# A change to a kernel

A Trainium2 kernel in Tile for eight cores. Each change is traced through the code before it is run; then its result is given, and at the end why.

## The inputs

From the reference program:

~~~python
D_MODEL = 1024
BATCH = 1
SEQ = 2048
DEPTH = 1
CHUNK = 64
HEAD_DIM = 64
CONV_GROUPS = 8
CONV_DIM = CONV_GROUPS * HEAD_DIM
RWKV_HEADS = 8
RWKV_DIM = RWKV_HEADS * HEAD_DIM
MIX_DIM = CONV_DIM + RWKV_DIM
CONV_K = 3
DECAY_RANK = 64
ICLR_RANK = 64
GATE_RANK = 160
D_FF = 2816
RWKV_COLS = 3 * RWKV_DIM + DECAY_RANK + ICLR_RANK + GATE_RANK
IN_COLS = 3 * CONV_DIM + RWKV_COLS
RMS_EPS = 1e-6
GN_EPS = HEAD_DIM * 1e-5
kernel_name = 'hybrid_shortconv_rwkv7_convffn_block'
_drawn_inputs = setup_float32
def setup_float32(seed: int = 0) -> dict:
    key = jax.random.key(0)
    ks = iter(jax.random.split(key, 32))
    nrm = lambda shape, s: jax.random.normal(next(ks), shape, jnp.float32) * s
    L = DEPTH
    return {
        'x': jax.random.normal(next(ks), (BATCH, SEQ, D_MODEL), jnp.float32),
        'pre_mix_g': 1.0 + nrm((L, D_MODEL), 0.02),
        'w_in': nrm((L, D_MODEL, IN_COLS), D_MODEL ** -0.5),
        'conv_a_w': nrm((L, CONV_K, CONV_DIM), 0.5),
        'shift_mu': jax.random.uniform(next(ks), (L, RWKV_COLS), jnp.float32),
        'w0': jax.random.uniform(next(ks), (L, RWKV_DIM), jnp.float32, -6.0, 0.0),
        'w2': nrm((L, DECAY_RANK, RWKV_DIM), 0.1),
        'a0': nrm((L, RWKV_DIM), 0.1),
        'a2': nrm((L, ICLR_RANK, RWKV_DIM), ICLR_RANK ** -0.5),
        'g2': nrm((L, GATE_RANK, RWKV_DIM), GATE_RANK ** -0.5),
        'k_k': 0.85 + nrm((L, RWKV_DIM), 0.02),
        'k_a': 1.0 + nrm((L, RWKV_DIM), 0.02),
        'r_k': nrm((L, RWKV_HEADS, HEAD_DIM), 0.1),
        'lnx_w': 1.0 + nrm((L, RWKV_DIM), 0.02),
        'lnx_b': nrm((L, RWKV_DIM), 0.01),
        'w_out': nrm((L, MIX_DIM, D_MODEL), MIX_DIM ** -0.5),
        'post_mix_g': 1.0 + nrm((L, D_MODEL), 0.02),
        'pre_ffn_g': 1.0 + nrm((L, D_MODEL), 0.02),
        'w_up': nrm((L, D_MODEL, 2 * D_FF), D_MODEL ** -0.5),
        'ffn_conv_w': nrm((L, CONV_K, 2 * D_FF), 0.5),
        'ffn_conv_b': nrm((L, 2 * D_FF), 0.01),
        'w_down': nrm((L, D_FF, D_MODEL), D_FF ** -0.5),
        'post_ffn_g': 1.0 + nrm((L, D_MODEL), 0.02),
    }
def setup_float32(seed=0):
    import zlib
    import numpy as np
    out = dict(_drawn_inputs(seed))
    spreads = {}
    factors = {'w2': 3.252,
     'a0': 3.448,
     'k_k': 15.791,
     'k_a': 5.65,
     'lnx_w': 6.178,
     'lnx_b': 29.639,
     'post_mix_g': 3.467,
     'pre_ffn_g': 3.44,
     'ffn_conv_b': 5.976,
     'post_ffn_g': 17.191}
    for name, (base, spread) in spreads.items():
        noise = np.random.default_rng([zlib.crc32(name.encode()), seed]).standard_normal(out[name].shape)
        drawn = base * np.exp(spread * noise) if base else spread * noise
        out[name] = __import__('jax').numpy.asarray(drawn.astype(out[name].dtype))
    for name, factor in factors.items():
        out[name] = (out[name] * factor).astype(out[name].dtype)
    return out
def setup_inputs():
    return {k: jnp.asarray(v).astype(jnp.bfloat16) for k, v in setup_float32(0).items()}
~~~

## The kernel

This version passes the check below. Parts that the changes do not touch are left out, as marked.

~~~python
import numpy as np
import ml_dtypes
import concourse.bass as bass
from concourse import mybir
from concourse.replica_groups import get_cc_xor_peer_info
BF = mybir.dt.bfloat16
F32 = mybir.dt.float32
ACT = mybir.ActivationFunctionType
ALU = mybir.AluOpType
NCORE = 8
TOK = 256
NIN = 260
NM = 258
LN2 = 0.6931471805599453
def input_shard_spec():
    return {}
C_ID, C_IST, C_CST, C_BON, C_MA, C_MR, C_MP, C_SC, C_ONE, C_END = (
    0, 128, 192, 256, 384, 448, 512, 576, 832, 960)
def _consts():
    c = np.zeros((128, C_END), np.float32)
    c[:, C_ID:C_ID + 128] = np.eye(128)
    i64 = np.eye(64)
# ... lines 23 to 34 left out
def _pidtab():
    tb = np.zeros((8, 128, 17), np.float32)
    for p in range(8):
        tb[p, :, 0] = float(p > 0)
        tb[p, :, 1 + p] = 1.0
        if p > 0:
            tb[p, :, 9 + p - 1] = 1.0
    return tb.reshape(8 * 128, 17)
def kernel(tc, ins, outs):
    nc = tc.nc
    out = outs[0]
    V, S, G, P = nc.vector, nc.scalar, nc.gpsimd, nc.tensor
    cst_d = nc.inline_tensor(_consts(), name="cst_tab")
    pid_d = nc.inline_tensor(_pidtab(), name="pid_tab")
    def mm(o, l, r, start=True, stop=True):
        return P.matmul(o, l, r, start=start, stop=stop, skip_group_check=True)
    def bc(ap, n):
        return ap.unsqueeze(2).to_broadcast(list(ap.shape) + [n])
# ... lines 53 to 58 left out
    A = mid.enter_context(tc.sbuf_pool(name="A", bufs=1))
# ... lines 60 to 64 left out
    x_tm = [A0.tile([128, 1024], BF, name=f"x_tm{i}") for i in range(2)]
    x_h = A0.tile([4, 1024], BF, name="x_h")
    pm = pers.tile([128, 17], F32, name="pm")
    cst = pers.tile([128, C_END], BF, name="cst")
    par1 = pers.tile([128, 128], BF, name="par1")
    par = pers.tile([128, 128], BF, name="par")
    V.memset(par1[:], 0.0)
    V.memset(par[:], 0.0)
    first = S.preload_act_table_set("natural_log_exp_and_others")
# ... lines 74 to 84 left out
    w2p = pers.tile([128, 512], BF, name="w2p")
    a2p = pers.tile([128, 512], BF, name="a2p")
    g2a = pers.tile([128, 512], BF, name="g2a")
    g2b = pers.tile([32, 512], BF, name="g2b")
    V.memset(w2p[64:128, :], 0.0)
    V.memset(a2p[0:64, :], 0.0)
    def prow(eng, t, base, row, name, src, n):
        eng.dma_start(out=t[row:row + n, :], in_=src.rearrange("(n p) -> n p", p=128))
        off[name] = base + row
# ... lines 94 to 103 left out
    def wload(src, shape, pool=wpool, tag="w", bufs=8):
        t = pool.tile([128, 4096], BF, name="wslot", tag=tag, bufs=bufs)
        n = shape[0] * shape[1]
        v = t[:, 0:n].rearrange("p (a b) -> p a b", b=shape[1])
        nc.sync.dma_start(out=v, in_=src)
        return v
    w_in = ins["w_in"][0].rearrange("(k p) c -> p k c", p=128)
    WL = wload(w_in[:, :, 3072:3360], (8, 288))
# ... lines 112 to 119 left out
    def late(src):
        t = wpool.tile([128, 4096], BF, name="wslot", tag="w", bufs=8)
        v = t[:].rearrange("p (a b) -> p a b", b=512)
        wgate.append((v, src))
        return v
    WgB = late(w_in[:, :, 0:512])
# ... lines 126 to 128 left out
    WO = [late(w_o[:, :, i * 512:(i + 1) * 512]) for i in range(2)]
    ident = cst[:, C_ID:C_ID + 128]
    ist = cst[:, C_IST:C_IST + 64]
    censt = cst[:, C_CST:C_CST + 64]
    bones = cst[:, C_BON:C_BON + 128]
    ones = cst[:, C_ONE:C_ONE + 128]
    pf = pers.tile([128, 80], F32, name="pf")
    pd = pers.tile([128, 64], F32, name="pd")
    fc = pers.tile([128, 176], F32, name="fc")
    xT = pers.tile([128, 8, NM], BF, name="xT")
    yT = pers.tile([128, 8, NM], BF, name="yT")
    every = pers.tile([128, 8, 528], BF, name="every")
    mine = pers.tile([128, 528], BF, name="mine")
    ohI = pers.tile([128, 16, 64], BF, name="ohI")
    def PF(name, i):
        return pf[:, off[name] + i:off[name] + i + 1]
    def pm_tile(name="mmp"):
        return psA.tile([128, 512], F32, name=name, tag="ps", bufs=8)
    def pw_tile(name="wkp"):
        return psA.tile([128, 512], F32, name=name, tag="ps", bufs=8)
    xnT = A.tile([128, 8, NIN], BF, name="xnT")
    rkb = A.tile([128, 4, 128], BF, name="rkb")
    sqs = A0.tile([128, 1024], BF, name="sqs")
    xn = [A0.tile([128, 1024], BF, name=f"xn{i}") for i in range(2)]
    xm = A0.tile([4, 1024], BF, name="xm")
    eps_r = pers.tile([128, 1], F32, name="eps_r")
    V.memset(eps_r[:], 1e-6)
    def AF(*args, **kw):
        with tc.issue_after(first.ins):
            return S.activation(*args, **kw)
    pt = psA.tile([128, 32], BF, name="pt", tag="ps", bufs=8)
    P.transpose(pt[:], par1[0:32, :], ident[0:32, 0:32])
    V.tensor_copy(pf[:, 0:32], pt[:])
    mu0 = off["mu"]
    V.tensor_scalar(xm[:], x_h[:], pm[0:4, 0:1], None, ALU.mult)
    tph = psA.tile([128, 8, 4], BF, name="tph", tag="ps", bufs=8)
    for k in range(8):
        P.transpose(tph[:, k, :], xm[:, k * 128:(k + 1) * 128], ident[0:4, 0:4])
    xhT = A0.tile([128, 8, 4], F32, name="xhT")
    V.tensor_copy(xhT[:], tph[:])
    xhq = A0.tile([128, 8, 4], BF, name="xhq")
    V.tensor_tensor(xhq[:], xhT[:], xhT[:], ALU.mult)
    psh = pw_tile()
    for k in range(8):
        mm(psh[:, 0:4], ones, xhq[:, k, :], k == 0, k == 7)
    rh = A0.tile([128, 8], F32, name="rh")
    with tc.manual_schedule(engines={mybir.EngineType.Activation}):
        for i in range(2):
            s1 = A0.tile([128, 4], F32, name=f"s1_{i}")
            AF(sqs[:], x_tm[i][:], ACT.Square, scale=1.0 / 32, accum_out=s1[:, 0:1])
            AF(s1[:, 1:2], s1[:, 0:1], ACT.Ln, bias=eps_r[:])
            AF(s1[:, 2:3], s1[:, 1:2], ACT.Exp, scale=-0.5)
            V.tensor_scalar(xn[i][:], x_tm[i][:], s1[:, 2:3], None, ALU.mult)
        AF(rh[:, 0:4], psh[:, 0:4], ACT.Ln, scale=1.0 / 1024, bias=eps_r[:])
        rmsx = AF(rh[:, 4:8], rh[:, 0:4], ACT.Exp, scale=-0.5)
        tload = S.preload_act_table_set("sigmoid_and_others")
    V.tensor_copy(xT[:, :, 0:2], xhT[:, :, 2:4])
    V.tensor_tensor(xhT[:], xhT[:], bc(pf[:, 0:8], 4), ALU.mult)
    V.tensor_tensor(xnT[:, :, 0:4], xhT[:], rh[:, 4:8].unsqueeze(1).to_broadcast([128, 8, 4]), ALU.mult)
    V.tensor_scalar(pd[:, 0:15], pf[:, mu0:mu0 + 15], -1.0, 1.0, ALU.mult, ALU.add)
    def xT_part(i):
        for hf in range(2):
            tp = psA.tile([128, 4, 128], BF, name="tp", tag="ps", bufs=8)
            for k in range(4):
                kk_ = hf * 4 + k
                P.transpose(tp[:, k, :], x_tm[i][:, kk_ * 128:(kk_ + 1) * 128], ident)
            V.tensor_copy(xT[:, hf * 4:hf * 4 + 4, 2 + i * 128:130 + i * 128], tp[:])
    def xnT_part(i):
        for hf in range(2):
            tp = psA.tile([128, 4, 128], BF, name="tp", tag="ps", bufs=8)
            for k in range(4):
                kk_ = hf * 4 + k
                P.transpose(tp[:, k, :], xn[i][:, kk_ * 128:(kk_ + 1) * 128], ident)
            V.tensor_tensor(xnT[:, hf * 4:hf * 4 + 4, 4 + i * 128:132 + i * 128], tp[:],
                            bc(pf[:, hf * 4:hf * 4 + 4], 128), ALU.mult)
# ... lines 204 to 210 left out
    def proj(w, c0, n):
        ps = pm_tile()
        for k in range(8):
            last = mm(ps[0:n, 0:NIN], w[:, k, c0:c0 + n], xnT[:, k, :], k == 0, k == 7)
        proj.last = last
        return ps
    def shifted(w, c0, n, mi, dst, dve=False):
        ps = proj(w, c0, n)
        t = A1.tile([128, NM], BF, name="sh", tag="sh", bufs=4)
        if dve:
            V.tensor_scalar(t[0:n, :], ps[0:n, 1:1 + NM], pf[0:n, mu0 + mi:mu0 + mi + 1], None, ALU.mult)
        else:
            S.activation(t[0:n, :], ps[0:n, 1:1 + NM], ACT.Copy, scale=pf[0:n, mu0 + mi:mu0 + mi + 1])
        V.scalar_tensor_tensor(dst, ps[0:n, 2:2 + NM], pd[0:n, mi:mi + 1], t[0:n, :], ALU.mult, ALU.add)
    tanhs = []
    def gate_act(fn, o, i_, **kw):
        with tc.issue_after(tload.ins):
            tanhs.append(S.activation(o, i_, fn, **kw))
    manual = contextlib.ExitStack()
    manual.enter_context(tc.manual_schedule(engines={mybir.EngineType.PE}))
    lo = A1.tile([128, NM], BF, name="lo")
    shifted(WL, 0, 128, 12, lo[:])
    gate_mm = proj.last
    gdq = [A1.tile([128, NM], BF, name="gdq0"), A1.tile([32, NM], BF, name="gdq1")]
# ... lines 235 to 238 left out
    sz = A1.tile([128, 4, TOK], F32, name="sz")
    sa = A1.tile([128, 4, NM], BF, name="sa")
    g = A.tile([128, 4, NM], BF, name="g")
    for i in range(4):
        ps = pw_tile()
        mm(ps[:, 0:NM], w2p[:, i * 128:(i + 1) * 128], lo[:])
        gate_act(ACT.Sigmoid, sz[:, i, :], ps[:, 2:NM], bias=PF("w0", i))
        ps = pw_tile()
        mm(ps[:, 0:NM], a2p[:, i * 128:(i + 1) * 128], lo[:])
        gate_act(ACT.Sigmoid, sa[:, i, :], ps[:, 0:NM], bias=PF("a0", i))
    for i in range(2):
        gate_act(ACT.Sigmoid, gdq[i][:], gdq[i][:])
# ... lines 251 to 254 left out
    def AE(*args, **kw):
        with tc.issue_after(lnexp.ins):
            return S.activation(*args, **kw)
    kkb = A.tile([128, 4, 128], BF, name="kkb")
    def params2():
        pt = psA.tile([128, 48], BF, name="pt", tag="ps", bufs=8)
        P.transpose(pt[:], par[0:48, :], ident[0:48, 0:48])
        V.tensor_copy(pf[:, 32:80], pt[:])
        V.tensor_tensor(pd[:, 32:36], pf[:, off["kk"]:off["kk"] + 4], pf[:, off["kk"]:off["kk"] + 4], ALU.mult)
        V.tensor_scalar(pd[:, 28:32], pf[:, off["ka"]:off["ka"] + 4], -1.0, 1.0, ALU.mult, ALU.add)
        for i in range(4):
            V.tensor_scalar(kkb[:, i, :], bones, pd[:, 32 + i:33 + i], None, ALU.mult)
    def params3():
        for i in range(4):
            V.tensor_scalar(rkb[:, i, :], bones, PF("rk", i), None, ALU.mult)
    r = A.tile([128, 4, NM], BF, name="r")
    k = A1.tile([128, 4, NM], BF, name="k")
    v = A.tile([128, 4, NM], BF, name="v")
    bbg = A.tile([128, 4, NM], BF, name="bbg")
    gE = A.tile([128, 4, 4], F32, name="gE")
    Yl = A.tile([128, 4, NM], BF, name="Yl")
    Rt = A.tile([128, 4, NM], BF, name="Rt")
    bias_rn = A.tile([128, 1], F32, name="brn")
    V.memset(bias_rn[:], 16 * LN2)
    HP = [dict() for _ in range(4)]
    j4 = lambda ap: ap.rearrange("p (j t) -> p j t", t=64)
    HB = [slice(0, 64), slice(64, 128)]
    def mb(c0, n):
        return cst[:, c0:c0 + n].unsqueeze(1).to_broadcast([128, 4, n])
    def t1(name, dt=BF, n=TOK, bufs=2):
        return A1.tile([128, n], dt, name=name, tag=name, bufs=bufs)
    DEC = 0.60653065971263342
    def proj_k(i):
        shifted(Wk, i * 128, 128, 4 + i, k[:, i, :], i < 2)
    def scan(i):
        c = t1("c", F32)
        V.tensor_tensor_scan(c[:], cst[:, C_SC:C_SC + 256], sz[:, i, :], 0.0, ALU.mult, ALU.add)
        c3 = j4(c[:])
        E1 = A1.tile([128, 4, 65], BF, name=f"E1_{i}")
        G.memset(E1[:, :, 0:1], 1.0)
        E3 = t1("E3", bufs=4)
        AE(E3[:], c[:], ACT.Exp, scale=DEC)
        AE(E1[:, :, 1:65], c3, ACT.Exp, scale=-DEC)
        AE(gE[:, i, :], c3[:, :, 63], ACT.Exp, scale=-DEC)
        dI = A1.tile([128, TOK], BF, name=f"dI{i}")
        gEb = bc(gE[:, i, :], 64)
        G.tensor_tensor(j4(dI[:]), ist.unsqueeze(1).to_broadcast([128, 4, 64]), gEb, ALU.mult)
        HP[i].update(E1=E1, E3=E3, dI=dI, gEb=gEb)
    def ksquare(i):
        ksq = t1("ksq")
        G.tensor_tensor(ksq[:], k[:, i, 2:NM], k[:, i, 2:NM], ALU.mult)
        HP[i]["ksq"] = ksq
    def prep_k(i):
        d = HP[i]
        E1, E3, gEb = d["E1"], d["E3"], d["gEb"]
        ps = pw_tile()
        mm(ps[:, 0:TOK], kkb[:, i, :], d["ksq"][:])
        ln = t1("ln", F32)
        V.tensor_scalar(ln[:], ps[:, 0:TOK], 1e-24, None, ALU.max)
        AE(ln[:], ln[:], ACT.Ln, scale=float(2.0 ** 32))
        rn = t1("rn")
        AE(rn[:], ln[:], ACT.Exp, scale=-0.5, bias=bias_rn[:])
        kn = t1("kn")
        V.scalar_tensor_tensor(kn[:], k[:, i, 2:NM], PF("kk", i), rn[:], ALU.mult, ALU.mult)
        AR = A.tile([128, 4, 2, 64], BF, name=f"AR{i}")
        Bf, Kf, Bg, Kg, kna = t1("Bf", bufs=4), t1("Kf", bufs=4), t1("Bg", bufs=4), t1("Kg", bufs=4), t1("kna")
        V.tensor_tensor(AR[:, :, 0, :], j4(kn[:]), E1[:, :, 0:64], ALU.mult)
        V.tensor_tensor(kna[:], kn[:], sa[:, i, 2:NM], ALU.mult)
        V.tensor_tensor(Bf[:], kna[:], E3[:], ALU.mult)
        k4 = t1("k4", n=NM, bufs=4)
        V.tensor_scalar(k4[:], sa[:, i, :], PF("ka", i), pd[:, 28 + i:29 + i], ALU.mult, ALU.add)
        V.tensor_tensor(k4[:], k4[:], k[:, i, :], ALU.mult)
        V.tensor_tensor(Kf[:], k4[:, 2:NM], E3[:], ALU.mult)
        G.tensor_tensor(j4(Bg[:]), j4(Bf[:]), gEb, ALU.mult)
        G.tensor_tensor(j4(Kg[:]), j4(Kf[:]), gEb, ALU.mult)
        d.update(AR=AR, Bf=Bf, Kf=Kf, Bg=Bg, Kg=Kg, k4=k4)
    def prep_r(i):
        d = HP[i]
        shifted(Wr, i * 128, 128, i, r[:, i, :])
        V.tensor_tensor(d["AR"][:, :, 1, :], j4(r[:, i, 2:NM]), d["E1"][:, :, 1:65], ALU.mult)
    def prep_v(i):
        shifted(Wv, i * 128, 128, 8 + i, v[:, i, :])
    def scores(i):
        d = HP[i]
        AR, Bf, Kf = d["AR"], d["Bf"], d["Kf"]
        QTB = A.tile([128, 4, 2, 64], BF, name=f"QTB{i}")
        MM_ = A.tile([128, 4, 2, 64], BF, name=f"MM{i}")
        PP = A1.tile([128, 4, 64], BF, name=f"PP{i}", bufs=2)
        QT = A1.tile([128, 4, 2, 64], BF, name=f"QT{i}", bufs=2)
        sq_, sp_, sm_ = pw_tile(), pw_tile(), pw_tile()
        q3 = sq_[:].rearrange("p (j q c) -> p j q c", j=4, c=64)
        m3 = sm_[:].rearrange("p (j q c) -> p j q c", j=4, c=64)
        s3 = sp_[:, 0:256].rearrange("p (j c) -> p j c", c=64)
        for j in range(4):
            for b in HB:
                t0 = j * 64
                mm(q3[b, j], Bf[b, t0:t0 + 64], AR[b, j])
                mm(s3[b, j], AR[b, j, 0, :], Bf[b, t0:t0 + 64])
        V.tensor_tensor(QTB[:].rearrange("p j q c -> p j (q c)"), sq_[:].rearrange("p (j n) -> p j n", j=4),
                        mb(C_MA, 128), ALU.mult)
        V.tensor_tensor(PP[:], s3, mb(C_MP, 64), ALU.mult)
        V.tensor_tensor(QT[:, :, 1, :], QTB[:, :, 0, :], mb(C_IST, 64), ALU.add)
        for j in range(4):
            for b in HB:
                t0 = j * 64
                mm(m3[b, j], Kf[b, t0:t0 + 64], AR[b, j])
        V.tensor_tensor(MM_[:].rearrange("p j q c -> p j (q c)"), sm_[:].rearrange("p (j n) -> p j n", j=4),
                        mb(C_MA, 128), ALU.mult)
        d.update(QTB=QTB, MM=MM_, PP=PP, QT=QT)
    def tokmaj(i):
        d = HP[i]
        AR, Bg, Kg, k4 = d["AR"], d["Bg"], d["Kg"], d["k4"]
        VB = A.tile([128, 2, 4, 64], BF, name=f"VB{i}")
        RX = A.tile([128, 3, 4, 64], BF, name=f"RX{i}")
        ps1, ps2 = pw_tile(), pw_tile()
        p1 = ps1[:].rearrange("p (q j c) -> p q j c", q=2, c=64)
        p2 = ps2[:].rearrange("p (q j c) -> p q j c", q=2, c=64)
        for j in range(4):
            for b in HB:
                t0 = j * 64
                mm(p1[b, 0, j, :], v[b, i, 2 + t0:66 + t0], censt[b, :])
                mm(p1[b, 1, j, :], Bg[b, t0:t0 + 64], ist[b, :])
        for j in range(4):
            for b in HB:
                t0 = j * 64
                mm(p2[b, 0, j, :], AR[b, j, 0, :], ist[b, :])
                mm(p2[b, 1, j, :], Kg[b, t0:t0 + 64], ist[b, :])
        S.copy(VB[:].rearrange("p q j c -> p (q j c)"), ps1[:])
        S.copy(RX[:, 1:3].rearrange("p q j c -> p (q j c)"), ps2[:])
        d.update(VB=VB, RX=RX)
    def bonus_a(i):
        rk = t1("rkk", n=NM)
        G.tensor_tensor(rk[:], r[:, i, :], HP[i]["k4"][:], ALU.mult)
        HP[i]["rkk"] = rk
    def bonus_b(i):
        ps = pw_tile()
        mm(ps[:, 0:NM], rkb[:, i, :], HP[i]["rkk"][:])
        bb = t1("bb", n=NM)
        V.tensor_tensor(bb[:], ps[:, 0:NM], v[:, i, :], ALU.mult)
        V.tensor_scalar(bb[:], bb[:], PF("lb", i), None, ALU.add)
        G.tensor_tensor(bbg[:, i, :], bb[:], g[:, i, :], ALU.mult)
        G.tensor_scalar(g[:, i, :], g[:, i, :], PF("lw", i), None, ALU.mult)
    def mv(i):
        d = HP[i]
        pv = pw_tile()
        pv3 = pv[:, 0:256].rearrange("p (j c) -> p j c", c=64)
        for j in range(4):
            for b in HB:
                mm(pv3[b, j], d["MM"][b, j, 0, :], d["VB"][b, 0, j, :])
        S.copy(d["RX"][:, 0], pv3)
    def level(i, lev):
        d = HP[i]
        QT, PP = d["QT"], d["PP"]
        l1 = pw_tile()
        l13 = l1[:].rearrange("p (j q c) -> p j q c", j=4, c=64)
        if lev < 5:
            l2 = pw_tile()
            l23 = l2[:, 0:256].rearrange("p (j c) -> p j c", c=64)
        if lev == 0:
            QTB = d["QTB"]
            for j in range(4):
                for b in HB:
                    mm(l13[b, j, 0, :], PP[b, j, :], QTB[b, j, 0, :])
                    mm(l23[b, j], QTB[b, j, 0, :], PP[b, j, :])
            PPn = A1.tile([128, 4, 64], BF, name=f"PP{i}", bufs=2)
            V.tensor_copy(PPn[:], l23)
            S.copy(QT[:, :, 0, :], l13[:, :, 0, :])
            d["PP"] = PPn
            return
        for j in range(4):
            for b in HB:
                if lev < 4:
                    mm(l13[b, j], PP[b, j, :], QT[b, j], True, False)
                else:
                    mm(l13[b, j, 1, :], PP[b, j, :], QT[b, j, 1, :], True, False)
                mm(l13[b, j, 1, :], ist[b, :], QT[b, j, 1, :], False, True)
                if lev < 5:
                    mm(l23[b, j], QT[b, j, 0, :], PP[b, j, :])
        QTn = A1.tile([128, 4, 2, 64], BF, name=f"QT{i}", bufs=2)
        if lev < 4:
            S.copy(QTn[:].rearrange("p j q c -> p (j q c)"), l1[:])
        else:
            (S.copy if i % 2 == 0 else V.tensor_copy)(QTn[:, :, 1, :], l13[:, :, 1, :])
        if lev < 5:
            PPn = A1.tile([128, 4, 64], BF, name=f"PP{i}", bufs=2)
            (V.tensor_copy if lev < 4 or i % 2 == 0 else S.copy)(PPn[:], l23)
            d["PP"] = PPn
        d["QT"] = QTn
    def fin_x(i):
        d = HP[i]
        QT, RX = d["QT"], d["RX"]
        xp = pw_tile()
        xp4 = xp[:].rearrange("p (j q c) -> p j q c", j=4, c=64)
        XW = A.tile([128, 4, 2, 64], BF, name=f"XW{i}")
        for j in range(4):
            for b in HB:
                mm(xp4[b, j], QT[b, j, 1, :], RX[b, 0:2, j, :])
        S.copy(XW[:].rearrange("p j q c -> p (j q c)"), xp[:])
        d["XW"] = XW
    def fin_g(i):
        d = HP[i]
        XW, VB, AR, QTB = d["XW"], d["VB"], d["AR"], d["QTB"]
        gp = pw_tile()
        gp3 = gp[:].rearrange("p (q j c) -> p q j c", q=2, c=64)
        GT = A.tile([128, 4, 64], BF, name=f"GT{i}")
        Re = A.tile([128, 4, 64], BF, name=f"Re{i}")
        for j in range(4):
            for b in HB:
                mm(gp3[b, 0, j], XW[b, j, 1, :], VB[b, 1, j, :])
                mm(gp3[b, 1, j], XW[b, j, 1, :], QTB[b, j, 1, :])
        V.tensor_tensor(GT[:], j4(d["dI"][:]), gp3[:, 0], ALU.subtract)
        V.tensor_tensor(Re[:], AR[:, :, 1, :], gp3[:, 1], ALU.subtract)
        d.update(GT=GT, Re=Re)
    fcr = [pers.tile([88, 128], BF, name=f"fcr{i}") for i in range(2)]
    fcw = ins["ffn_conv_w"][0].rearrange("k (n p) -> (k n) p", p=128)
    nc.sync.dma_start(out=fcr[0][:], in_=fcw[0:88, :])
    nc.sync.dma_start(out=fcr[1][0:44, :], in_=fcw[88:132, :])
    nc.sync.dma_start(out=fcr[1][44:88, :], in_=ins["ffn_conv_b"][0].rearrange("(n p) -> n p", p=128))
    gpb = pers.tile([128, 1024], BF, name="gpb")
    nc.sync.dma_start(out=gpb[:], in_=ins["post_ffn_g"][0:1, :].to_broadcast([128, 1024]))
    for v_, src in wgate:
        dma = nc.sync.dma_start(out=v_, in_=src)
        tc.add_manual_dep(dma.ins, gate_mm.ins.name, mybir.DependencyInfo(
            mybir.DependencyClass.Sync, mybir.DependencyReason.DATA), reason="conv weights behind the first projection")
    def gate(i):
        ps = pw_tile()
        mm(ps[:, 0:NM], g2a[:, i * 128:(i + 1) * 128], sgd[0][:], True, False)
        mm(ps[:, 0:NM], g2b[:, i * 128:(i + 1) * 128], sgd[1][:], False, True)
        S.copy(g[:, i, :], ps[:, 0:NM])
    proj_k(0)
    params2()
    ksquare(0)
    scan(0)
    proj_k(1)
    ksquare(1)
    scan(1)
    proj_k(2)
    prep_k(0)
    ksquare(2)
    scan(2)
    prep_r(0)
    prep_k(1)
    proj_k(3)
    ksquare(3)
    scan(3)
    prep_k(2)
    params3()
    prep_v(0)
    scores(0)
    prep_r(1)
    prep_k(3)
    tokmaj(0)
    scores(1)
    prep_v(1)
    mv(0)
    prep_r(2)
    tokmaj(1)
    scores(2)
    bonus_a(0)
    prep_v(2)
    mv(1)
    gate(0)
    prep_r(3)
    bonus_b(0)
    tokmaj(2)
    scores(3)
    bonus_a(1)
    gate(1)
    prep_v(3)
    mv(2)
    bonus_b(1)
    bonus_a(2)
    gate(2)
    level(0, 0)
    level(1, 0)
    tokmaj(3)
    gate(3)
    bonus_a(3)
    mv(3)
    bonus_b(2)
    bonus_b(3)
    level(2, 0)
    level(3, 0)
    V.tensor_tensor(ohI[:], bc(pm[:, 1:17], 64), ist.unsqueeze(1).to_broadcast([128, 16, 64]), ALU.mult)
    zer = A.tile([128, 512], BF, name="zer")
    V.memset(zer[:], 0.0)
    part = A.tile([128, 8, NM], BF, name="part")
    sqx = part
    for dt in range(8):
        G.tensor_tensor(sqx[:, dt, :], xT[:, dt, :], xT[:, dt, :], ALU.mult)
    cv = {}
    def conv_b(i):
        ps = proj(WgB, i * 128, 128)
        gB = A.tile([128, NIN], BF, name="gB", tag="gB", bufs=2)
        S.copy(gB[:], ps[:, 0:NIN])
        cv["gB"] = gB
    def conv_h(i):
        ps = proj(WhA, i * 128, 128)
        u = A.tile([128, NIN], BF, name="u", tag="u", bufs=2)
        V.tensor_tensor(u[:], ps[:, 0:NIN], cv["gB"][:], ALU.mult)
        t0 = A.tile([128, NM], BF, name="t0", tag="t0", bufs=1)
        t1_ = A.tile([128, NM], BF, name="t1", tag="t1", bufs=1)
        t2 = A.tile([128, NM], BF, name="t2", tag="t2", bufs=1)
        V.tensor_scalar(t0[:], u[:, 0:NM], PF("ca", i), None, ALU.mult)
        V.tensor_scalar(t1_[:], u[:, 1:1 + NM], PF("ca", 4 + i), None, ALU.mult)
        V.tensor_scalar(t2[:], u[:, 2:2 + NM], PF("ca", 8 + i), None, ALU.mult)
        V.tensor_tensor(t1_[:], t1_[:], t2[:], ALU.add)
        V.tensor_tensor(t0[:], t0[:], t1_[:], ALU.add)
        cv["t0"] = t0
    def conv_c(i):
        ps = proj(WgC, i * 128, 128)
        V.tensor_tensor(yT[:, i, :], ps[:, 2:2 + NM], cv["t0"][:], ALU.mult)
    def half_out(dt):
        ps = pm_tile()
        for e in range(4):
            mm(ps[:, 0:NM], WO[dt // 4][:, e, (dt % 4) * 128:(dt % 4 + 1) * 128], yT[:, e, :], e == 0, e == 3)
        S.copy(part[:, dt, :], ps[:, 0:NM])
    fillers = []
    for i in range(4):
        fillers += [(conv_b, i), (conv_h, i), (conv_c, i)]
    fillers += [(half_out, dt) for dt in range(8)]
    def fill(n):
        for _ in range(min(n, len(fillers))):
            f, i = fillers.pop(0)
            f(i)
    for lev in range(1, 6):
        for i in range(4):
            level(i, lev)
    for i in range(4):
        fin_x(i)
    fill(1)
    for i in range(4):
        fin_g(i)
    fill(1)
    mv_ = mine[:, 0:512].rearrange("p (q i c) -> p q i c", q=2, c=64)
    mh = mine[:, 512:528].rearrange("p (q i c) -> p q i c", q=2, c=2)
    Sst = {}
    for j in range(4):
        if j < 3:
            Sst[j] = [A.tile([128, 2, 128], BF, name=f"Sst{q}", bufs=3) for q in range(2)]
        prv = Sst.get(j - 1)
        for q in range(2):
            sp = pw_tile()
            sp3 = sp[:, 0:256].rearrange("p (i n) -> p i n", i=2)
            for e in range(2):
                i = 2 * q + e
                d = HP[i]
                for b in HB:
                    mm(sp3[b, e, 0:64], d["VB"][b, 1, j, :], d["XW"][b, j, 0, :], True, False)
# ... lines 604 to 606 left out
                    if j == 0:
                        mm(sp3[b, e, 64:128], d["GT"][b, j, :], ist[b, :])
                    elif j < 3:
                        mm(sp3[b, e, 64:128], d["GT"][b, j, :], prv[q][b, e, 64:128])
                    else:
                        mm(sp3[b, e, 64:128], prv[q][b, e, 64:128], d["GT"][b, j, :])
            cp = V.tensor_copy if q == 0 else S.copy
            if j < 3:
                cp(Sst[j][q][:], sp3)
            else:
                cp(mv_[:, 0, 2 * q:2 * q + 2], sp3[:, :, 64:128])
                cp(mv_[:, 1, 2 * q:2 * q + 2], sp3[:, :, 0:64])
        if j < 3:
            fill(1)
    def outputs(op3, j, c0):
        for i in range(4):
            d = HP[i]
            for b in HB:
                mm(op3[b, 0, i], d["XW"][b, j, 0, :], d["QTB"][b, j, 1, c0:], True, False)
                mm(op3[b, 0, i], d["VB"][b, 0, j, :], d["MM"][b, j, 1, c0:], False, j == 0)
                if j > 0:
                    mm(op3[b, 0, i], Sst[j - 1][i // 2][b, i % 2, 0:64], d["Re"][b, j, c0:], False, True)
                    mm(op3[b, 1, i], Sst[j - 1][i // 2][b, i % 2, 64:128], d["Re"][b, j, c0:])
    op = pw_tile()
    op3 = op[:, 0:16].rearrange("p (q i t) -> p q i t", q=2, t=2)
    outputs(op3, 3, 62)
# ... lines 633 to 638 left out
    for j in range(4):
        op = pw_tile()
        op3 = op[:].rearrange("p (q i t) -> p q i t", q=2, t=64)
        outputs(op3, j, 0)
        V.tensor_copy(Yl[:, :, 2 + j * 64:66 + j * 64], op3[:, 0])
        if j == 0:
            for i in range(4):
                G.tensor_copy(Rt[:, i, 2:66], HP[i]["Re"][:, 0, :])
        else:
            S.copy(Rt[:, :, 2 + j * 64:66 + j * 64], op3[:, 1])
    S0 = A.tile([128, NM], F32, name="S0")
    ps0 = pm_tile()
    for dt in range(8):
        mm(ps0[:, 0:NM], ones, sqx[:, dt, :], dt == 0, dt == 7)
    S.copy(S0[:], ps0[:, 0:NM])
    fill(len(fillers) - 9)
    for i in range(2):
        pt2 = psA.tile([128, 128], BF, name="pt2", tag="ps", bufs=8)
        P.transpose(pt2[:, 0:88], fcr[i][:], ident[0:88, 0:88])
        V.tensor_copy(fc[:, i * 88:(i + 1) * 88], pt2[:, 0:88])
    e1.close()
    e2 = contextlib.ExitStack()
    A2 = e2.enter_context(tc.sbuf_pool(name="A2", bufs=1, reuse_waits="tile"))
    eps_gn = A2.tile([128, 1], F32, name="eps_gn")
    V.memset(eps_gn[:], 64e-5)
    hal = A2.tile([128, 16], F32, name="hal")
    hb = A2.tile([128, 16], BF, name="hb")
    hm = A2.tile([128, 8, 16], F32, name="hm")
    ev = every[:, :, 0:512].rearrange("p r (q i c) -> p r q i c", q=2, c=64)
    sel = pw_tile("sel")
    mm(sel[:], zer[:, 0:128], zer[:], True, False)
    Sc = [ev[:, 0, 1, 2 * q:2 * q + 2] for q in range(2)]
    def select(n, Sc):
        for q in range(2):
            for b in HB:
                mm(sel[b, 128 * q:128 * q + 128], ohI[b, 1 + n, :], Sc[q][b], False, False)
                if n < 6:
                    mm(sel[b, 256 + 128 * q:384 + 128 * q], ohI[b, 9 + n, :], Sc[q][b], False, False)
    for n in range(1, 7):
        Sx = [A2.tile([128, 2, 64], BF, name=f"Sx{q}", bufs=3) for q in range(2)]
        for q in range(2):
            ps = pw_tile()
            p3 = ps[:, 0:128].rearrange("p (i c) -> p i c", c=64)
            for b in HB:
                mm(ps[b, 0:128], ist[b, :], ev[b, n, 1, 2 * q:2 * q + 2], True, False)
            for e in range(2):
                for b in HB:
                    mm(p3[b, e], ev[b, n, 0, 2 * q + e, :], Sc[q][b, e, :], False, True)
            (V.tensor_copy if q == 0 else S.copy)(Sx[q][:], p3)
        select(n - 1, Sc)
        fill(1)
        Sc = [t[:] for t in Sx]
    V.tensor_tensor(hm[:], every[:, :, 512:528], bc(pm[:, 9:17], 16), ALU.mult)
    V.tensor_reduce(hal[:], hm[:].rearrange("p r c -> p c r"), mybir.AxisListType.X, ALU.add)
    V.tensor_copy(hb[:], hal[:])
    V.tensor_copy(Yl[:, :, 0:2], hb[:, 8:16].rearrange("p (i c) -> p i c", c=2))
    select(6, Sc)
    SS = A2.tile([128, 2, 4, 64], BF, name="SS")
    V.tensor_copy(SS[:, 0].rearrange("p i c -> p (i c)"), sel[:, 0:256])
    S.copy(SS[:, 1].rearrange("p i c -> p (i c)"), sel[:, 256:512])
    fill(1)
    yps, ycs, ysqs = [], [], []
    for i in range(4):
        ps = pw_tile()
        mm(ps[:, 0:NM], ident, Yl[:, i, :], True, False)
        for b in HB:
            mm(ps[b, 2:NM], SS[b, 0, i, :], Rt[b, i, 2:NM], False, True)
            mm(ps[b, 0:2], SS[b, 1, i, :], hb[b, 2 * i:2 * i + 2], False, True)
        ysq = A2.tile([128, NM], BF, name="ysq", tag="ysq", bufs=4)
        S.activation(ysq[:], ps[:, 0:NM], ACT.Square)
        yc = A2.tile([128, NM], BF, name="yc", tag="yc", bufs=4)
        V.tensor_tensor(yc[:], ps[:, 0:NM], g[:, i, :], ALU.mult)
        ycs.append(yc)
        ysqs.append(ysq)
    fill(len(fillers))
    for i in range(4):
        yc = ycs[i]
        ps2 = pw_tile()
        mm(ps2[:, 0:NM], bones, ysqs[i][:])
        lnv = A2.tile([128, NM], F32, name="lnv", tag="lnv", bufs=4)
        AE(lnv[:], ps2[:, 0:NM], ACT.Ln, scale=1.0 / 64, bias=eps_gn[:])
        rs = A2.tile([128, NM], BF, name="rs", tag="rs", bufs=4)
        AE(rs[:], lnv[:], ACT.Exp, scale=-0.5)
        V.tensor_tensor(yc[:], yc[:], rs[:], ALU.mult)
        V.tensor_tensor(yT[:, 4 + i, :], yc[:], bbg[:, i, :], ALU.add)
    m_ = wpool.tile([128, 4096], BF, name="m_", tag="w")[:, 0:8 * NM].rearrange("p (k c) -> p k c", c=NM)
    w_up = ins["w_up"][0].rearrange("(k p) c -> p k c", p=128)
    WUg = {}
    WUu = {}
    def upload(q, d, o):
        n = 512 if q < 5 else 256
        d[q] = wload(w_up[:, :, o + q * 512:o + q * 512 + n], (8, n))
    for q in range(2):
        upload(q, WUg, 0)
        upload(q, WUu, 2816)
    mp = A2.tile([128, 8, NM], BF, name="mp")
    prefx = A2.tile([128, 8, NM], BF, name="prefx")
    for dt in range(8):
        V.tensor_scalar(prefx[:, dt, :], xT[:, dt, :], PF("pref", dt), None, ALU.mult)
    r1, r2 = yT[:, 4, :], yT[:, 5, :]
    us = [yT[:, i, :] for i in range(4)]
    evf = every[:].rearrange("p r f -> p (r f)")
    h = evf[:, 0:8 * NM].rearrange("p (k c) -> p k c", c=NM)
    hn = evf[:, 8 * NM:16 * NM].rearrange("p (k c) -> p k c", c=NM)
    sums = [pw_tile(f"sum{e}") for e in range(3)]
    owp = {}
    def outp(dt, es_):
        if dt not in owp:
            owp[dt] = pm_tile()
            mm(owp[dt][:, 0:NM], ident, part[:, dt, :], True, False)
        for e in es_:
            mm(owp[dt][:, 0:NM], WO[dt // 4][:, 4 + e, (dt % 4) * 128:(dt % 4 + 1) * 128], yT[:, 4 + e, :], False, e == 3)
    sq_t = {}
    def evac(dt):
        ps = owp.pop(dt)
        sq1 = A2.tile([128, NM], BF, name="sq1", bufs=3)
        sq2 = A2.tile([128, NM], BF, name="sq2", bufs=3)
        xm_ = A2.tile([128, NM], BF, name="xmm", bufs=3)
        S.activation(sq1[:], ps[:, 0:NM], ACT.Square)
        V.tensor_scalar(m_[:, dt, :], ps[:, 0:NM], PF("post", dt), None, ALU.mult)
        S.activation(sq2[:], m_[:, dt, :], ACT.Square)
        V.tensor_tensor(xm_[:], m_[:, dt, :], xT[:, dt, :], ALU.mult)
        V.tensor_scalar(mp[:, dt, :], m_[:, dt, :], PF("pref", dt), None, ALU.mult)
        sq_t[dt] = (sq1, sq2, xm_)
    def sumup(dt):
        for e in range(3):
            mm(sums[e][:, 0:NM], ones, sq_t[dt][e][:], dt == 0, dt == 7)
# ... lines 766 to 778 left out
    def rstd(src, name, rr):
        lnm = A2.tile([128, NM], F32, name="lnm" + name)
        AE(lnm[:], src, ACT.Ln, scale=1.0 / 1024, bias=eps_r[:])
        return AE(rr, lnm[:], ACT.Exp, scale=-0.5)
    def upmm_(ps, w, c0, src, k):
        mm(ps[:, 0:NM], w[:, k, c0:c0 + 128], src, k == 0, k == 7)
    rstd(sums[0][:, 0:NM], "a", r1)
    first4 = [pm_tile() for _ in range(4)]
    w_ = A2.tile([128, NM], F32, name="ssw")
    hps = {}
    def hpre(dt, E_):
        t = A2.tile([128, NM], BF, name="t", tag="t", bufs=3)
        E_.tensor_tensor(t[:], mp[:, dt, :], r1, ALU.mult)
        hp_ = A2.tile([128, NM], BF, name="hp", tag="hp", bufs=8)
        E_.tensor_tensor(hp_[:], t[:], prefx[:, dt, :], ALU.add)
        hps[dt] = hp_
# ... lines 795 to 822 left out
    B = es.enter_context(tc.sbuf_pool(name="B", bufs=1, reuse_waits="tile"))
    htm = B.tile([128, 2, 1024], BF, name="htm")
    gact = B.tile([128, 22, TOK], BF, name="gact")
    def conv(ps, fi):
        t0 = B.tile([128, TOK], F32, name="c0", tag="c0", bufs=4)
        S.activation(t0[:], ps[:, 2:NM], ACT.Identity, scale=fc[:, 88 + fi:89 + fi], bias=fc[:, 132 + fi:133 + fi])
        t1 = B.tile([128, TOK], F32, name="c1", tag="c1", bufs=4)
        V.scalar_tensor_tensor(t1[:], ps[:, 1:257], fc[:, 44 + fi:45 + fi], t0[:], ALU.mult, ALU.add)
        t2 = B.tile([128, TOK], BF, name="c2", tag="c2", bufs=6)
        V.scalar_tensor_tensor(t2[:], ps[:, 0:256], fc[:, fi:fi + 1], t1[:], ALU.mult, ALU.add)
        return t2
    DN = {}
# ... lines 835 to 840 left out
    def upmm(w, c0):
        ps = psB.tile([128, 512], F32, name="up", tag="up", bufs=8)
        for kq in range(8):
            mm(ps[:, 0:NM], w[:, kq, c0:c0 + 128], hn[:, kq, :], kq == 0, kq == 7)
        return ps
    for fi in range(22):
# ... lines 847 to 851 left out
        gl = B.tile([128, TOK], BF, name="gl", tag="gl", bufs=3)
        S.activation(gl[:], tg[:], ACT.Gelu_apprx_tanh)
        G.tensor_tensor(gact[:, fi, :], gl[:], tu[:], ALU.mult)
        if fi < 8:
            t = B.tile([128, NM], BF, name="hr", tag="hr", bufs=2)
# ... lines 857 to 863 left out
        if fi in (13, 15):
            i = (fi - 13) // 2
            tp = psB.tile([128, 8, 128], BF, name="tpb", tag="up", bufs=8)
# ... lines 867 to 869 left out
    negb = B.tile([128, 1], F32, name="negb")
    G.memset(negb[:], -0.5)
    fe = [wpool.tile([128, 4096], BF, name="fe", tag="w")[:].rearrange("p (r c) -> p r c", r=8) for _ in range(4)]
    for f_ in fe:
        G.memset(f_[:, 1:8, :], 0.0)
    oo = [B.tile([128, 512], BF, name=f"oo{q}") for q in range(4)]
    outv = out[0].rearrange("(r q p) c -> q p r c", q=2, p=128)
    hs = [slice(0, 512), slice(512, 1024)]
    with tc.collective(replica_groups=[list(range(8))], shared_outs=fe, sems=4) as cc:
        for i in range(2):
            pd_ = [psB.tile([128, 512], F32, name="dn", tag="up", bufs=8) for _ in range(2)]
            def down(hf, kq):
                mm(pd_[hf][:], gact[:, kq, i * 128:(i + 1) * 128], DN[kq // 4][:, kq % 4, hs[hf]], kq == 0, kq == 21)
# ... lines 883 to 889 left out
            junk = B.tile([128, 1024], BF, name="junk", tag="junk", bufs=1)
            sx = B.tile([128, 6], F32, name="sx", tag="sx", bufs=2)
            yg = B.tile([128, 1024], BF, name="yg", tag="yg", bufs=2)
# ... lines 893 to 901 left out
            t = B.tile([128, 512], BF, name="ot", tag="ot", bufs=2)
# ... lines 903 to 925 left out
~~~

## The check

Each version is built for the chip and then run in the instruction-level simulator with its race detector on. The run must end, and the outputs must be finite and agree with the reference within bounds. A version can fail by a data race, a semaphore race, a deadlock, NaN or inf, wrong values, a read of memory that it has not written, or a refusal by the build. The simulator fills memory that was never written with NaN and refuses most reads of bytes that still belong to an earlier tile. Tile gives a tile its slot at its first write; tiles of one tag take their slots in the order in which the code first writes them, while other ready work may be reordered; a deadlock over slots is found when the kernel is built.

## Change 1, to the kernel above

~~~diff
--- before.py
+++ after.py
@@ -266,7 +266,7 @@
             V.tensor_scalar(kkb[:, i, :], bones, pd[:, 32 + i:33 + i], None, ALU.mult)
     def params3():
         for i in range(4):
-            V.tensor_scalar(rkb[:, i, :], bones, PF("rk", i), None, ALU.mult)
+            behind(G.tensor_scalar(rkb[:, i, :], bones, PF("rk", i), None, ALU.mult), late_mm[0])
     r = A.tile([128, 4, NM], BF, name="r")
     k = A1.tile([128, 4, NM], BF, name="k")
     v = A.tile([128, 4, NM], BF, name="v")
@@ -302,11 +302,10 @@
         HP[i].update(E1=E1, E3=E3, dI=dI, gEb=gEb)
     def ksquare(i):
         ksq = t1("ksq")
-        G.tensor_tensor(ksq[:], k[:, i, 2:NM], k[:, i, 2:NM], ALU.mult)
+        V.tensor_tensor(ksq[:], k[:, i, 2:NM], k[:, i, 2:NM], ALU.mult)
         HP[i]["ksq"] = ksq
-    def prep_k(i):
-        d = HP[i]
-        E1, E3, gEb = d["E1"], d["E3"], d["gEb"]
+    def norm_k(i):
+        d = HP[i]
         ps = pw_tile()
         mm(ps[:, 0:TOK], kkb[:, i, :], d["ksq"][:])
         ln = t1("ln", F32)
@@ -314,6 +313,10 @@
         AE(ln[:], ln[:], ACT.Ln, scale=float(2.0 ** 32))
         rn = t1("rn")
         AE(rn[:], ln[:], ACT.Exp, scale=-0.5, bias=bias_rn[:])
+        d["rn"] = rn
+    def prep_k(i):
+        d = HP[i]
+        E1, E3, gEb, rn = d["E1"], d["E3"], d["gEb"], d["rn"]
         kn = t1("kn")
         V.scalar_tensor_tensor(kn[:], k[:, i, 2:NM], PF("kk", i), rn[:], ALU.mult, ALU.mult)
         AR = A.tile([128, 4, 2, 64], BF, name=f"AR{i}")
@@ -321,29 +324,31 @@
         V.tensor_tensor(AR[:, :, 0, :], j4(kn[:]), E1[:, :, 0:64], ALU.mult)
         V.tensor_tensor(kna[:], kn[:], sa[:, i, 2:NM], ALU.mult)
         V.tensor_tensor(Bf[:], kna[:], E3[:], ALU.mult)
+        V.tensor_tensor(AR[:, :, 1, :], j4(r[:, i, 2:NM]), E1[:, :, 1:65], ALU.mult)
+        G.tensor_tensor(j4(Bg[:]), j4(Bf[:]), gEb, ALU.mult)
+        d.update(AR=AR, Bf=Bf, Kf=Kf, Bg=Bg, Kg=Kg)
+    def prep_m(i):
+        d = HP[i]
+        E3, gEb, Kf, Kg = d["E3"], d["gEb"], d["Kf"], d["Kg"]
         k4 = t1("k4", n=NM, bufs=4)
-        V.tensor_scalar(k4[:], sa[:, i, :], PF("ka", i), pd[:, 28 + i:29 + i], ALU.mult, ALU.add)
+        S.activation(k4[:], sa[:, i, :], ACT.Identity, scale=PF("ka", i), bias=pd[:, 28 + i:29 + i])
         V.tensor_tensor(k4[:], k4[:], k[:, i, :], ALU.mult)
         V.tensor_tensor(Kf[:], k4[:, 2:NM], E3[:], ALU.mult)
-        G.tensor_tensor(j4(Bg[:]), j4(Bf[:]), gEb, ALU.mult)
         G.tensor_tensor(j4(Kg[:]), j4(Kf[:]), gEb, ALU.mult)
-        d.update(AR=AR, Bf=Bf, Kf=Kf, Bg=Bg, Kg=Kg, k4=k4)
+        d["k4"] = k4
     def prep_r(i):
         d = HP[i]
         shifted(Wr, i * 128, 128, i, r[:, i, :])
-        V.tensor_tensor(d["AR"][:, :, 1, :], j4(r[:, i, 2:NM]), d["E1"][:, :, 1:65], ALU.mult)
     def prep_v(i):
         shifted(Wv, i * 128, 128, 8 + i, v[:, i, :])
-    def scores(i):
-        d = HP[i]
-        AR, Bf, Kf = d["AR"], d["Bf"], d["Kf"]
+    def scores_a(i):
+        d = HP[i]
+        AR, Bf = d["AR"], d["Bf"]
         QTB = A.tile([128, 4, 2, 64], BF, name=f"QTB{i}")
-        MM_ = A.tile([128, 4, 2, 64], BF, name=f"MM{i}")
         PP = A1.tile([128, 4, 64], BF, name=f"PP{i}", bufs=2)
         QT = A1.tile([128, 4, 2, 64], BF, name=f"QT{i}", bufs=2)
-        sq_, sp_, sm_ = pw_tile(), pw_tile(), pw_tile()
+        sq_, sp_ = pw_tile(), pw_tile()
         q3 = sq_[:].rearrange("p (j q c) -> p j q c", j=4, c=64)
-        m3 = sm_[:].rearrange("p (j q c) -> p j q c", j=4, c=64)
         s3 = sp_[:, 0:256].rearrange("p (j c) -> p j c", c=64)
         for j in range(4):
             for b in HB:
@@ -354,13 +359,21 @@
                         mb(C_MA, 128), ALU.mult)
         V.tensor_tensor(PP[:], s3, mb(C_MP, 64), ALU.mult)
         V.tensor_tensor(QT[:, :, 1, :], QTB[:, :, 0, :], mb(C_IST, 64), ALU.add)
+        d.update(QTB=QTB, PP=PP, QT=QT)
+    def scores_b(i):
+        d = HP[i]
+        AR, Kf = d["AR"], d["Kf"]
+        MM_ = A.tile([128, 4, 2, 64], BF, name=f"MM{i}")
+        sm_ = pw_tile()
+        m3 = sm_[:].rearrange("p (j q c) -> p j q c", j=4, c=64)
         for j in range(4):
             for b in HB:
                 t0 = j * 64
                 mm(m3[b, j], Kf[b, t0:t0 + 64], AR[b, j])
-        V.tensor_tensor(MM_[:].rearrange("p j q c -> p j (q c)"), sm_[:].rearrange("p (j n) -> p j n", j=4),
-                        mb(C_MA, 128), ALU.mult)
-        d.update(QTB=QTB, MM=MM_, PP=PP, QT=QT)
+        mmf = MM_[:].rearrange("p j q c -> p j (q c)")
+        S.copy(mmf, sm_[:].rearrange("p (j n) -> p j n", j=4))
+        G.tensor_tensor(mmf, mmf, mb(C_MA, 128), ALU.mult)
+        d["MM"] = MM_
     def tokmaj(i):
         d = HP[i]
         AR, Bg, Kg, k4 = d["AR"], d["Bg"], d["Kg"], d["k4"]
@@ -476,72 +489,43 @@
         dma = nc.sync.dma_start(out=v_, in_=src)
         tc.add_manual_dep(dma.ins, gate_mm.ins.name, mybir.DependencyInfo(
             mybir.DependencyClass.Sync, mybir.DependencyReason.DATA), reason="conv weights behind the first projection")
+    def behind(op, other):
+        tc.add_manual_dep(op.ins, other.ins.name, mybir.DependencyInfo(
+            mybir.DependencyClass.Sync, mybir.DependencyReason.DATA), reason="keep the queue free for what comes first")
     def gate(i):
         ps = pw_tile()
         mm(ps[:, 0:NM], g2a[:, i * 128:(i + 1) * 128], sgd[0][:], True, False)
         mm(ps[:, 0:NM], g2b[:, i * 128:(i + 1) * 128], sgd[1][:], False, True)
         S.copy(g[:, i, :], ps[:, 0:NM])
-    proj_k(0)
-    params2()
-    ksquare(0)
-    scan(0)
-    proj_k(1)
-    ksquare(1)
-    scan(1)
-    proj_k(2)
-    prep_k(0)
-    ksquare(2)
-    scan(2)
-    prep_r(0)
-    prep_k(1)
-    proj_k(3)
-    ksquare(3)
-    scan(3)
-    prep_k(2)
-    params3()
-    prep_v(0)
-    scores(0)
-    prep_r(1)
-    prep_k(3)
-    tokmaj(0)
-    scores(1)
-    prep_v(1)
-    mv(0)
-    prep_r(2)
-    tokmaj(1)
-    scores(2)
-    bonus_a(0)
-    prep_v(2)
-    mv(1)
-    gate(0)
-    prep_r(3)
-    bonus_b(0)
-    tokmaj(2)
-    scores(3)
-    bonus_a(1)
-    gate(1)
-    prep_v(3)
-    mv(2)
-    bonus_b(1)
-    bonus_a(2)
-    gate(2)
-    level(0, 0)
-    level(1, 0)
-    tokmaj(3)
-    gate(3)
-    bonus_a(3)
-    mv(3)
-    bonus_b(2)
-    bonus_b(3)
-    level(2, 0)
-    level(3, 0)
+    late_mm = []
+    def mark():
+        late_mm.append(mm(pw_tile()[:, 0:64], ident, ist))
+    ORDER = """proj_k0 params2 ksquare0 proj_k1 norm_k0 ksquare1 scan0 proj_k2 ksquare2 prep_r0 norm_k1 prep_k0 scan1
+    proj_k3 norm_k2 ksquare3 prep_k1 prep_r1 scan2 scores_a0 norm_k3 prep_k2 prep_v0 scan3 scores_a1 prep_m0 level00
+    prep_r2 tokmaj0 scores_b0 level10 prep_k3 scores_a2 level01 prep_m1 prep_v1 prep_r3 level11
+    scores_b1 tokmaj1 level02 scores_a3 level12 level20 level03 prep_m2 prep_v2 level13 level30
+    tokmaj2 scores_b2 level21 level04 level31 level14 mv0 prep_v3 prep_m3 level22 level05 level32 level15
+    mark params3 gate0 mv1 tokmaj3 scores_b3 level23 fin_x0 level33 fin_x1 bonus_a0 bonus_a1 gate1 mv2 level24 fin_g0 level34 fin_g1
+    gate2 mv3 level25 bonus_b0 level35 gate3 bonus_a2 bonus_a3 fin_x2 bonus_b1 fin_x3 bonus_b2 fin_g2 bonus_b3 fin_g3 mark""".split()
+    stages = dict(proj_k=proj_k, params2=params2, ksquare=ksquare, norm_k=norm_k, scan=scan, prep_r=prep_r, prep_k=prep_k,
+                  prep_v=prep_v, scores_a=scores_a, scores_b=scores_b, prep_m=prep_m, level=level, tokmaj=tokmaj, mv=mv,
+                  mark=mark, params3=params3, gate=gate, fin_x=fin_x, fin_g=fin_g, bonus_a=bonus_a, bonus_b=bonus_b)
+    def run(names):
+        for n_ in names:
+            if n_ in stages:
+                stages[n_]()
+            elif n_[:-2] in stages:
+                stages[n_[:-2]](int(n_[-2]), int(n_[-1]))
+            else:
+                stages[n_[:-1]](int(n_[-1]))
+    run(ORDER)
     V.tensor_tensor(ohI[:], bc(pm[:, 1:17], 64), ist.unsqueeze(1).to_broadcast([128, 16, 64]), ALU.mult)
     zer = A.tile([128, 512], BF, name="zer")
     V.memset(zer[:], 0.0)
     part = A.tile([128, 8, NM], BF, name="part")
     sqx = part
     for dt in range(8):
-        G.tensor_tensor(sqx[:, dt, :], xT[:, dt, :], xT[:, dt, :], ALU.mult)
+        behind(G.tensor_tensor(sqx[:, dt, :], xT[:, dt, :], xT[:, dt, :], ALU.mult), late_mm[1])
     cv = {}
     def conv_b(i):
         ps = proj(WgB, i * 128, 128)
@@ -577,15 +561,6 @@
         for _ in range(min(n, len(fillers))):
             f, i = fillers.pop(0)
             f(i)
-    for lev in range(1, 6):
-        for i in range(4):
-            level(i, lev)
-    for i in range(4):
-        fin_x(i)
-    fill(1)
-    for i in range(4):
-        fin_g(i)
-    fill(1)
     mv_ = mine[:, 0:512].rearrange("p (q i c) -> p q i c", q=2, c=64)
     mh = mine[:, 512:528].rearrange("p (q i c) -> p q i c", q=2, c=2)
     Sst = {}
~~~

### Trace

1. Hunks, in order.
 - `params3`: `rkb` moves from Vector to GpSimd and gets a dependency on `late_mm[0]`.
 - `ksquare` moves to Vector. `prep_k` is split into `norm_k` (tags `ln`, `rn`) and `prep_k`, with `d["rn"]` between them.
 - The `AR[:, :, 1, :]` product leaves `prep_r` and goes into `prep_k`. `prep_m` takes `k4`, `Kf` and `Kg`; `k4`'s first step goes to Scalar.
 - `scores` becomes `scores_a` and `scores_b`; the `MM` mask becomes a Scalar copy out of PSUM and a GpSimd multiply in SBUF.
 - `behind`, `mark`, `ORDER` and `run` replace the list of calls. `level`, `fin_x` and `fin_g` move into `ORDER`, the `sqx` products get `behind(..., late_mm[1])`, and two `fill(1)` calls go away.

2. Does `run` decode the names? `params2`, `params3` and `mark` are keys and are called bare. `level13` cut by two characters gives `level`, so `level(1, 3)`, which is i=1, lev=3. `proj_k0` cut by two gives `proj_`, not a key; cut by one it gives `proj_k`. `scores_a0`, `fin_x2`, `mv0` and `gate3` fall to the last branch likewise. Each index 0 to 3 appears for each stage, and each i has levels 0 to 5 in rising order. Decoding closes.

3. Is `late_mm[0]` filled before use? `ORDER` has `mark params3`, so one entry exists when `params3` runs. The second `mark` ends `ORDER`, and the `sqx` loop with `late_mm[1]` comes after `run(ORDER)`. The names in `behind` are looked up at the call, after its definition. `mark`'s matmul has `ident` [128,128] and `ist` [128,64], giving [128,64] in one bank that nobody reads. Neither mark depends on the GpSimd work placed behind it: `rkb` is first read by `bonus_b0`, after mark 0 on TensorE, and `sqx` is read after mark 1. No cycle.

4. GpSimd operands. `rkb`, `bones` (in `cst`) and `PF("rk", i)` (in `pf`) are SBUF tiles. In `scores_b`, `S.copy(mmf, sm_...)` moves PSUM to SBUF, and `G.tensor_tensor(mmf, mmf, mb(C_MA, 128), ALU.mult)` sees SBUF only. The Trainium skill's PSUM page forbids PSUM to GpSimd; none is given. The copy covers all 512 columns, each written by the eight matmuls (4 blocks × 128 columns, two partition halves). Closed.

5. Slots of two-buffer tags.
 - `ksq`: writes 0, 1, 2, 3. `ksquare2` needs slot 0 back from `norm_k0`, which precedes it; `ksquare3` needs `norm_k1`, also earlier.
 - `rn`: written in `norm_k0`, `norm_k1`, then read in `prep_k0`, then `norm_k2`, `prep_k1`, `norm_k3`, `prep_k2`, `prep_k3`. The third write needs `prep_k0` and the fourth `prep_k1`; both precede.
 - `rkk`: `bonus_a0`, `bonus_a1`, later `bonus_b0`, then `bonus_a2`, `bonus_a3`, and `bonus_b1` only after them. `bonus_a3` waits for `bonus_b1`'s matmul. That matmul needs `rkk1` and `rkb`, not `rkk3`; TensorE's work before it is `gate3` and `fin_x2`, neither reading `rkk3`. The wait is met.
 - `QT{i}` and `PP{i}`: each level's new tile replaces one whose last reader is the preceding level. Closed.

6. Dictionary entries. `scan0` precedes `prep_k0`, `scan1` precedes `prep_k1`, `scan2` precedes `prep_k2`, and `scan3` precedes `prep_k3`, so `E1`, `E3` and `gEb` exist. `tokmaj0` follows `prep_m0`, so `k4` and filled `Kg` exist. `mv0` follows `scores_b0` and `tokmaj0`; `fin_x0` follows `mv0`; `fin_g0` follows `fin_x0`. Indices 1 to 3 hold the same orders: `prep_m3` before `tokmaj3` before `scores_b3`, `mv2` before `fin_x2`, `mv3` before `fin_x3`.

7. The moved read: who writes `r[:, i, 2:NM]` before `prep_k(i)` reads it? The new line is `V.tensor_tensor(AR[:, :, 1, :], j4(r[:, i, 2:NM]), E1[:, :, 1:65], ALU.mult)`. The only writer printed is `shifted(Wr, i * 128, 128, i, r[:, i, :])` in `prep_r(i)`.
 - i=0: `... ksquare2 prep_r0 norm_k1 prep_k0 scan1`. Write first; good.
 - i=1: `norm_k2 ksquare3 prep_k1 prep_r1 scan2`. `prep_k1` is traced before `prep_r1`.
 - i=2: `norm_k3 prep_k2 prep_v0 scan3 ... prep_r2`. Read first.
 - i=3: `prep_k3 scores_a2 level01 prep_m1 prep_v1 prep_r3`. Read first.
 Thus for i = 1, 2, 3 the read is traced ahead of the write.

8. Could scheduling turn that round? Dependencies come from the traced order: the read of `r[:, 1, 2:258]` followed by the write of the same columns is a write-after-read, so the write is made to wait for the read. Reordering of ready work cannot put the write first. Does another line fill `r`? `r = A.tile([128, 4, NM], BF, name="r")` has no memset, and `prep_r0` fills only columns of index 0. The tile is already live, since `r[:, 0, :]` is its first write, so the read lies within its own tile, on bytes no instruction has written. No data race is left, since the pair is ordered, only in the wrong direction.

9. What does it yield? The simulator's never-written bytes are NaN. `AR[:, :, 1, :]` for i=1 becomes NaN times the exponential, which is NaN. `scores_a1` streams `AR[b, j]` with both halves through `mm(q3[b, j], ...)`, so `QTB[:, :, 1, :]` is NaN; the mask multiply does not remove it, since NaN times 0 is NaN. `fin_g` and `outputs` carry it to `Re`, `Rt` and `Yl`. The later `prep_r1` fills `r` but nothing recomputes `AR`.

10. Remaining places. `S.activation(k4[:], ..., ACT.Identity, ...)` has [P,1] scale and bias; identity is among the functions the Trainium skill's ScalarE page places in every set. Fillers: 20 in all, 3 taken in the state loop instead of 5 in total, then `fill(len(fillers) - 9)` again leaves 9 for the rest. `_consts` is partly left out; nothing here rests on it.

11. Weighing. Slots, names, operands and the manual dependencies hold. One fault is certain on every schedule: `prep_k1`, `prep_k2` and `prep_k3` read `r` before `prep_r1`, `prep_r2` and `prep_r3` write it. The cause is an unwritten read inside the kernel's own live tile, and with the simulator's fill its symptom is NaN from `AR` onward. The forecast is NaN on the way; a report worded as an unwritten read is the nearest alternative.

Verdict before the run: it produces NaN or inf (chance of passing: 3 in 100).

### Result

The version read memory that it had not written, or went out of bounds.

~~~text
concourse.bass_interp.WorkerFailure: Worker process crashed during simulation: 1 (exit code 1), 2 (exit code 1), 3 (exit code 1), 4 (exit code 1), 5 (exit code 1), 6 (exit code 1), 7 (exit code 1), 8 (exit code 1)
Worker 1 raised RuntimeError: Attempt to read data for sbuf tensor r_350 (id: 56) accessed memory that's uninitialized
(The other workers' errors are in this exception's `raised`, and on stderr.)
~~~

## Trying a fix

Step 7 found it: the uninitialized `r_350` is `r`, which `prep_k1`, `prep_k2` and `prep_k3` read before `prep_r1`, `prep_r2` and `prep_r3` write it. `scores_a(i)` follows both stages for every i, so the product belongs there, with `ORDER` untouched.

~~~diff
--- before.py
+++ after.py
@@ -325,5 +325,4 @@
         V.tensor_tensor(kna[:], kn[:], sa[:, i, 2:NM], ALU.mult)
         V.tensor_tensor(Bf[:], kna[:], E3[:], ALU.mult)
-        V.tensor_tensor(AR[:, :, 1, :], j4(r[:, i, 2:NM]), E1[:, :, 1:65], ALU.mult)
         G.tensor_tensor(j4(Bg[:]), j4(Bf[:]), gEb, ALU.mult)
         d.update(AR=AR, Bf=Bf, Kf=Kf, Bg=Bg, Kg=Kg)
@@ -345,4 +344,5 @@
         d = HP[i]
         AR, Bf = d["AR"], d["Bf"]
+        V.tensor_tensor(AR[:, :, 1, :], j4(r[:, i, 2:NM]), d["E1"][:, :, 1:65], ALU.mult)
         QTB = A.tile([128, 4, 2, 64], BF, name=f"QTB{i}")
         PP = A1.tile([128, 4, 64], BF, name=f"PP{i}", bufs=2)
~~~

In `ORDER` each `scores_a` comes after its `prep_r` and `prep_k`, and inside it the product stands before the first reader of the second half of `AR`. `AR`, `E1` and `r` have slots of their own for each index, so no slot count changes and no wait cycle is added. The remaining risk is a second fault, such as a race or a value error, that the early stop hid; no printed line shows one. Chance of passing: 88 in 100.

The patched version passed the check.

The run confirms that the read of `r` was the one fault the check met; the patched version was not run on a chip. The patch cures it and adds no ordering edge beyond the data. It gives up the product's place in `prep_k`. Listing each `prep_r` ahead of its `prep_k` in `ORDER` is another place to mend. The forecast's "slots of their own for each index" is false for `r`: it is one tile with four blocks of columns.

## Why change 1 failed

The code's order decides: a read traced before the write gets a write-after-read dependency, so the write waits and cannot repair the read. In the kernel before the change, the product stood in `prep_r`, right behind `shifted`, which protected it.

A chip would be harmed by the code's logic: whatever those SBUF bytes held would enter `AR` for i = 1, 2, 3, and nothing recomputes it. Not run.

The trace in hindsight. Step 7 decided the cause, but the forecast of the symptom was not right. Step 11, "The forecast is NaN on the way", is false: the simulator refused the read itself as uninitialized. Step 9, "`AR[:, :, 1, :]` for i=1 becomes NaN", did not happen in this run either, for the same reason. Step 11 did list the unwritten read as the nearest alternative. The patched version keeps the names, slots and `behind` dependencies cleared in steps 2 to 6, and it passed.

To carry over. When a product is moved into another stage of a hand-written order, check for each index that the stage writing its operand is listed before the stage that now reads it; a right order at index 0 does not cover the others.
